# A change to a kernel

A Trainium2 kernel in Tile. Each change is traced through the code before it is run; then its result is given, and at the end why.

## The inputs

From the reference program:

~~~python
D_MODEL = 1024
BATCH = 1
SEQ = 512
DEPTH = 1
CONV_K = 4
CHUNK = 64
NORM_EPS = 1e-6
DT_MIN = 1e-3
DT_MAX = 1e-1
S5_GROUP = 16
S5_STATE = 64
S5_WIDTH = 3 * D_MODEL // 8
S5_GROUPS = S5_WIDTH // S5_GROUP
GDN_HEADS = 4
GDN_DK = 128
GDN_DV = 128
GDN_QK = GDN_HEADS * GDN_DK
GDN_WIDTH = GDN_HEADS * GDN_DV
SSD_HEAD_DIM = 64
SSD_WIDTH = D_MODEL // 2
SSD_HEADS = SSD_WIDTH // SSD_HEAD_DIM
SSD_GROUPS = 2
SSD_HPG = SSD_HEADS // SSD_GROUPS
SSD_STATE = 64
SSD_BC = SSD_GROUPS * SSD_STATE
LRU_WIDTH = D_MODEL // 2
LRU_BLOCK = 64
LRU_BLOCKS = LRU_WIDTH // LRU_BLOCK
LRU_C = 8.0
N_BRANCH = 4
BRANCH_WIDTHS = (S5_WIDTH, GDN_WIDTH, SSD_WIDTH, LRU_WIDTH)
MIX_WIDTH = sum(BRANCH_WIDTHS)
CONV_SILU_WIDTHS = (GDN_QK, GDN_QK, GDN_WIDTH, SSD_WIDTH, SSD_BC, SSD_BC)
CONV_SILU_CH = sum(CONV_SILU_WIDTHS)
CONV_CH = CONV_SILU_CH + LRU_WIDTH
REST_WIDTHS = (S5_WIDTH, GDN_HEADS, GDN_HEADS, GDN_WIDTH, SSD_WIDTH, SSD_HEADS, LRU_WIDTH, N_BRANCH * D_MODEL)
~~~

The reference program's inputs, by name, type and shape:

~~~text
x: float32 [1, 512, 1024]
c: float32 [1, 1024]
ln_mix_g: float32 [1, 1024]
ln_ffn_g: float32 [1, 1024]
ln_final_g: float32 [1024]
ada_w: float32 [1, 1024, 6144]
ada_b: float32 [1, 6144]
w_in: float32 [1, 1024, 8848]
conv_w: float32 [1, 4, 2816]
conv_b: float32 [1, 2816]
s5_lambda_re: float32 [1, 24, 64]
s5_lambda_im: float32 [1, 24, 64]
s5_log_dt: float32 [1, 24]
s5_b_re: float32 [1, 24, 64, 16]
s5_b_im: float32 [1, 24, 64, 16]
s5_c_re: float32 [1, 24, 16, 64]
s5_c_im: float32 [1, 24, 16, 64]
s5_d: float32 [1, 384]
s5_glu_w: float32 [1, 384, 384]
s5_glu_b: float32 [1, 384]
gdn_a_log: float32 [1, 4]
gdn_dt_bias: float32 [1, 4]
gdn_norm_w: float32 [1, 128]
ssd_a_log: float32 [1, 8]
ssd_dt_bias: float32 [1, 8]
ssd_d: float32 [1, 8]
ssd_norm_w: float32 [1, 512]
lru_lambda: float32 [1, 512]
lru_wr: float32 [1, 8, 64, 64]
lru_br: float32 [1, 512]
lru_wi: float32 [1, 8, 64, 64]
lru_bi: float32 [1, 512]
w_branch: float32 [1, 1920, 1024]
w_out: float32 [1, 1024, 1024]
ffn_w13: float32 [1, 1024, 5632]
ffn_w2: float32 [1, 2816, 1024]
~~~

## The kernel

This version passes the check below. Parts that the changes do not touch are left out, as marked.

~~~python
import numpy as np
from contextlib import ExitStack
import concourse.bass as bass
import concourse.tile as tile
from concourse import mybir
from concourse.masks import make_identity
F32 = mybir.dt.float32
F32R = mybir.dt.float32r
AF = mybir.ActivationFunctionType
ALU = mybir.AluOpType
AX = mybir.AxisListType
P = 128
S = 512
D = 1024
NCH = 4
FFN = 2816
NFF = FFN // P
COL = dict(q=0, k=512, v=1024, xs=1536, B=2048, C=2176, xl=2304, u=2816,
           zg=3208, zs=3720, gl=4240, gate=4752)
BROW = {0: (0, 3), 1: (384, 4), 2: (896, 4), 3: (1408, 4)}
PAR = {}
NPAR = [0, 0]
# ... lines 23 to 28 left out
GROUP = [("u", 0), ("u", 1), ("u", 2), ("k", 0), ("q", 0), ("k", 1)]
NG = len(GROUP)
TILES = [("q", 1), ("v", 0), ("v", 1)]
# ... lines 32 to 37 left out
TIDX = {k: i for i, k in enumerate(TILES)}
def tile_col(name, t):
    if name == "gate":
        return COL["gate"] + t[0] * D + t[1] * P
    return COL[name] + t * P
def build(tc, x, par, par2, gfin, adabf, ada0, ada, w_in, w_grp, w_small, gluw, lruw, wb0, wb1, wout, w13, w2, out, dbg=None):
    nc = tc.nc
    ctx = ExitStack()
    with ctx:
        _build(ctx, tc, nc, x, par, par2, gfin, adabf, ada0, ada, w_in, w_grp, w_small, gluw, lruw, wb0, wb1, wout, w13, w2, out, dbg or {})
def _build(ctx, tc, nc, x, par, par2, gfin, adabf, ada0, ada, w_in, w_grp, w_small, gluw, lruw, wb0, wb1, wout, w13, w2, out, dbg):
    V, A, G, T, SY = nc.vector, nc.scalar, nc.gpsimd, nc.tensor, nc.sync
    def pool(name, bufs=1, space=None):
        kw = {} if space is None else dict(space=space)
        return ctx.enter_context(tc.tile_pool(name=name, bufs=bufs, **kw))
# ... lines 53 to 56 left out
    def nm(s):
        uid[0] += 1
        return f"{s}_{uid[0]}"
    PS = bass.MemoryType.PSUM
    ps_st = ExitStack()
    psS = ps_st.enter_context(tc.tile_pool(name="psS", bufs=1, reuse_waits="tile", space=PS))
    psum_now = {}
    def psum_pool(key, bufs, stack, side="left"):
        psum_now[key] = (stack.enter_context(tc.tile_pool(name=nm("ps" + key), bufs=1, reuse_waits="tile", space=PS, side=side)), bufs)
    dram = pool("dram", space=bass.MemoryType.DRAM)
    def acc():
        return psA.tile([P, 512], F32, tag="acc", name=nm("acc"), bufs=2)
    def sm(key="s"):
        pl, bufs = psum_now[key]
        return pl.tile([P, 512], F32, tag="ps" + key, name=nm("ps" + key), bufs=bufs)
    ps_s, ps_g = ExitStack(), ExitStack()
    def dump(key, src):
        if key in dbg:
            SY.dma_start(out=dbg[key], in_=src)
    pts = [cst.tile([P, NPAR[k]], F32, name=f"pt{k}") for k in range(2)]
    with tc.high_priority(offset=3000000):
        SY.dma_start(out=pts[0], in_=par)
    def pv(n, i=None, w=1):
        t, o, ww = PAR[n]
        return pts[t][:, o:o + ww] if i is None else pts[t][:, o + i:o + i + w]
    ident = cst.tile([P, P], F32, name="ident")
    make_identity(nc, ident)
    onesr = cst.tile([P, P], F32R, name="onesr")
    ones = onesr.bitcast(F32)
    G.memset(ones, 1.0)
    IUr = cst.tile([P, P], F32R, name="IUr")
    IU = IUr.bitcast(F32)
    G.memset(IU, 1.0)
    SLr = cst.tile([P, P], F32R, name="SLr")
    SL = SLr.bitcast(F32)
    G.memset(SL, 1.0)
    iu_t = cst.tile([P, P], F32, name="iu_t")
    G.affine_select(iu_t, IU, [[1, P]], ALU.is_ge, 0.0, 0, -1)
    V.tensor_copy(IUr, iu_t)
    sl_t = cst.tile([P, P], F32, name="sl_t")
    G.affine_select(sl_t, SL, [[-1, P]], ALU.is_ge, 0.0, -1, 1)
    V.tensor_copy(SLr, sl_t)
    fl = lambda t: t.rearrange("p a b -> p (a b)")
    def const(v):
        t = cst.tile([P, 1], F32, name=nm("c"))
        G.memset(t, v)
        return t
# ... lines 104 to 106 left out
    id16 = cst.tile([32, 16], F32, name="id16")
    V.tensor_tensor(id16, ident[0:32, 0:16], ident[0:32, 16:32], ALU.add)
    wcount = [0]
    def weights(src, kt, cols=P, share=0):
        with tc.high_priority(offset=1000000):
            raw = wp.tile([P, kt, cols], F32, tag="raw", name=nm("raw"), bufs=3)
            SY.dma_start(out=raw, in_=src)
            hi = wp.tile([P, kt, cols], F32R, tag="whi", name=nm("whi"), bufs=2)
            lo = wp.tile([P, kt, cols], F32R, tag="wlo", name=nm("wlo"), bufs=2)
            A.copy(hi, raw)
            wcount[0] += 1
            eng = G if share and wcount[0] % share == 0 else V
            eng.tensor_tensor(lo, raw, hi.bitcast(F32), ALU.subtract)
        return hi, lo
    def split(src, hi, lo):
        A.copy(hi, src)
        V.tensor_tensor(lo, src, hi.bitcast(F32), ALU.subtract)
    def mm3(ps, whi, wlo, xhi, xlo, first, last):
        T.matmul(ps, lhsT=whi, rhs=xhi, start=first, stop=False)
        T.matmul(ps, lhsT=whi, rhs=xlo, start=False, stop=False)
        T.matmul(ps, lhsT=wlo, rhs=xhi, start=False, stop=last)
    hhi = hp.tile([P, 8, S], F32R, tag="hhi", name="hhi")
    hlo = hp.tile([P, 8, S], F32R, tag="hlo", name="hlo")
    cond = cst.tile([P, 8], F32, name="cond")
    with tc.high_priority(offset=3000000):
        A.activation(cond, pv("c"), AF.Silu)
    modT = cst.tile([P, 40], F32, name="modT")
    gtf = cst.tile([P, D], F32, name="gtf")
    gsc = cst.tile([P, 16], F32, name="gsc")
    def ada_sum(accum, raws):
        for kk, raw in enumerate(raws):
            if kk == 0:
                V.tensor_scalar(accum, raw, cond[:, 0:1], None, ALU.mult)
            else:
                V.scalar_tensor_tensor(accum, raw, cond[:, kk:kk + 1], accum, ALU.mult, ALU.add)
    def ada_piece(pc, accum):
        raws = []
        for kq in range(4):
            raw = wp.tile([P, 2, 512], F32, tag="raw", name=nm("ada"), bufs=3)
            SY.dma_start(out=raw, in_=ada[pc, kq])
            raws += [raw[:, k, :] for k in range(2)]
        ada_sum(accum, raws)
    def col_sums(ps, accum, n):
        for j in range(n):
            T.matmul(ps[:, j:j + 1], lhsT=accum[:, j * P:(j + 1) * P], rhs=ones[:, 0:1], start=True, stop=True)
    mix = ExitStack()
    mx = mix.enter_context(tc.tile_pool(name="mx", bufs=1, reuse_waits="tile"))
    xTd = dram.tile([8, P, S], F32, name="xTd")
    st_stack = ExitStack()
    st = st_stack.enter_context(tc.tile_pool(name="start", bufs=1, reuse_waits="tile"))
    sr_stack = ExitStack()
    sr = sr_stack.enter_context(tc.tile_pool(name="small", bufs=1, reuse_waits="tile", side="right"))
    def bank(tag="G"):
        return psS.tile([P, 512], F32, tag=tag, name=nm("ps" + tag), bufs=7 if tag == "G" else 1)
    with tc.high_priority(offset=2000000):
        xtok = st.tile([P, 4, D], F32, name="xtok")
        for t in range(4):
            SY.dma_start(out=xtok[:, t, :], in_=x[t * P:(t + 1) * P, :])
        wsm = sr.tile([P, 8, 16], F32, name="wsm")
        SY.dma_start(out=wsm, in_=w_small)
        ssq = cst.tile([P, 4], F32, name="ssq")
        for t in range(4):
            junk = st.tile([P, D], F32, tag="junk", name=nm("junk"))
            A.activation(junk, xtok[:, t, :], AF.Square, accum_out=ssq[:, t:t + 1])
        rst = cst.tile([P, 4], F32, name="rst")
        V.tensor_scalar(rst, ssq, 1.0 / D, 1e-6, ALU.mult, ALU.add)
        G.tensor_tensor(rst, rst, c_mh.to_broadcast([P, 4]), ALU.pow)
        xT = st.tile([P, 8, S], F32, name="xT")
        xn = st.tile([P, 8, S], F32, name="xn")
        pst = [bank() for _ in range(7)] + [bank("a")]
        for t in range(4):
            for j in range(8):
                T.transpose(pst[j][:, t * P:(t + 1) * P], xtok[:, t, j * P:(j + 1) * P], ident)
        rsb = st.tile([P, S], F32, name="rsb")
        for j in range(8):
            A.copy(xT[:, j, :], pst[j])
            if j == 0:
                psr = bank()
                for t in range(4):
                    dg = st.tile([P, P], F32, tag="dg", name=nm("dg"), bufs=2)
                    V.tensor_scalar(dg, ident, rst[:, t:t + 1], None, ALU.mult)
                    T.matmul(psr[:, t * P:(t + 1) * P], lhsT=ones, rhs=dg, start=True, stop=True)
                V.tensor_copy(rsb, psr)
        wst = sr.tile([P, 8, P], F32R, name="wst")
        G.memset(wst.bitcast(F32), 0.0)
        V.tensor_copy(wst[:, :, 0:16], wsm)
        V.tensor_tensor(wst[:, :, 16:32], wsm, wst[:, :, 0:16].bitcast(F32), ALU.subtract)
        mod2 = modT.rearrange("p (a b) -> p a b", b=8)
        adb2 = pv("adab").rearrange("p (a b) -> p a b", b=8)
        pgrp = None
        for j in range(8):
            raws = []
            for kh in range(2):
                raw = st.tile([P, 4, 256], F32, tag="adas", name=nm("adas"), bufs=4)
                SY.dma_start(out=raw, in_=ada0[j, kh])
                raws += [raw[:, k, :] for k in range(4)]
            graw = st.tile([P, NG * P], F32, tag="graw", name=nm("graw"), bufs=2)
            SY.dma_start(out=graw, in_=w_grp[j])
            ghi = st.tile([P, NG * P], F32R, tag="ghi", name=nm("ghi"), bufs=2)
            glo = st.tile([P, NG * P], F32R, tag="glo", name=nm("glo"), bufs=2)
            A.copy(ghi, graw)
            G.tensor_tensor(glo, graw, ghi.bitcast(F32), ALU.subtract)
            ac = st.tile([P, 256], F32, tag="acs", name=nm("acs"), bufs=2)
            ada_sum(ac, raws)
            psm = bank("a")
            col_sums(psm, ac, 2)
            V.tensor_tensor(mod2[:, 0:2, j], psm[:, 0:2], adb2[:, 0:2, j], ALU.add)
            V.scalar_tensor_tensor(gsc[:, j:j + 1], modT[:, 8 + j:9 + j], 1.0, pv("gmix", j), ALU.add, ALU.mult)
            V.tensor_tensor(xn[:, j, :], xT[:, j, :], rsb, ALU.mult)
            A.activation(hhi[:, j, :], xn[:, j, :], AF.Identity, bias=modT[:, j:j + 1], scale=gsc[:, j:j + 1])
            A.activation(xn[:, j, :], xn[:, j, :], AF.Identity, bias=modT[:, j:j + 1], scale=gsc[:, j:j + 1])
            V.tensor_tensor(hlo[:, j, :], xn[:, j, :], hhi[:, j, :].bitcast(F32), ALU.subtract)
            if pgrp is None:
                pgrp = [bank() for _ in range(7)]
            for i in range(NG):
                cs_ = slice(i * P, (i + 1) * P)
                mm3(pgrp[i], ghi[:, cs_], glo[:, cs_], hhi[:, j, :], hlo[:, j, :], j == 0, j == 7)
            T.matmul(pgrp[NG], lhsT=wst[:, j, :], rhs=hhi[:, j, :], start=(j == 0), stop=False)
            T.matmul(pgrp[NG], lhsT=wst[:, j, :], rhs=hlo[:, j, :], start=False, stop=(j == 7))
    with tc.high_priority(offset=1500000):
        SY.dma_start(out=pts[1], in_=par2)
    rows = cst.tile([32, S], F32, name="rows")
    with tc.high_priority(offset=500000):
        A.copy(rows, pgrp[NG][0:32, :])
    def proj(name, t):
        hi, lo = weights(w_in[TIDX[(name, t)]], 8)
        ps = acc()
        for k in range(8):
            mm3(ps, hi[:, k, :], lo[:, k, :], hhi[:, k, :], hlo[:, k, :], k == 0, k == 7)
        return ps
    def ct(shape=None):
        return mx.tile(shape or [P, S], F32, tag="ct", name=nm("ct"), bufs=4)
    def conv(name, t, dst, silu=True, ps=None):
        ps = ps or proj(name, t)
        ci = (COL[name] + t * P) // P
        y, z = ct(), ct()
        with tc.high_priority(offset=500000):
            A.copy(z, ps)
            A.activation(y, z, AF.Identity, bias=pv("cb", ci), scale=pv("cw", 4 * ci + 3))
            for s in (1, 2, 3):
# ... lines 247 to 249 left out
            src = y
            if len(dst.shape) == 3:
                src = y.rearrange("p (n w) -> p n w", n=dst.shape[1])
            SY.dma_start(out=dst, in_=src)
    def gated(name, t, dst, func):
        ps = proj(name, t)
        y = ct()
        with tc.high_priority(offset=500000):
            A.activation(y, ps, func)
            SY.dma_start(out=dst, in_=y)
    def softplus(dst, src, shape, pl, tag):
        def tl():
            return pl.tile(shape, F32, tag=tag, name=nm(tag), bufs=5)
# ... lines 263 to 277 left out
        V.tensor_scalar(n, src, 0.0, None, ALU.max)
        V.scalar_tensor_tensor(dst, e, 2.0, n, ALU.mult, ALU.add)
    d_qk = dram.tile([2, P, NCH, 2, 2, P], F32, name="d_qk")
    d_v = dram.tile([2, P, NCH, 2, P], F32, name="d_v")
    d_o = dram.tile([4, P, S], F32, name="d_o")
    d_u = dram.tile([3, P, S], F32, name="d_u")
    d_K = dram.tile([24, 16, 240], F32, name="d_K")
    d_xl = dram.tile([4, P, S], F32, name="d_xl")
    d_gl = dram.tile([4, P, S], F32, name="d_gl")
    d_xs = dram.tile([P, NCH, 6, P], F32, name="d_xs")
    d_ya = dram.tile([4, P, S], F32, name="d_ya")
    d_yd = dram.tile([4, P, S], F32, name="d_yd")
    d_yc = dram.tile([4, P, S], F32, name="d_yc")
    d_zg = dram.tile([4, P, S], F32, name="d_zg")
    d_zs = dram.tile([4, P, S], F32, name="d_zs")
    d_g = dram.tile([8, P, 4, S], F32, name="d_g")
    def mod_cols(pc):
        with tc.high_priority(offset=600000):
            ac = mx.tile([P, 512], F32, tag="ac", name=nm("ac"))
            ada_piece(pc, ac)
            ps = acc()
            col_sums(ps, ac, 4)
            V.tensor_tensor(modT[:, 16 + 4 * pc:20 + 4 * pc], ps[:, 0:4], pv("adab", 16 + 4 * pc, 4), ALU.add)
    with tc.tile_pool(name="s5p", bufs=1, reuse_waits="tile", side="right") as sp:
        def s12(n):
            return sp.tile([P, 12], F32, name=nm(n))
        MAG = 12582912.0
        def smallexp(dst, src, tl):
# ... lines 306 to 316 left out
            ki = sp.tile([P, 12], mybir.dt.int32, name="e_ki")
            V.tensor_copy(ki, k)
            V.tensor_tensor(p, p, ki.bitcast(F32), ALU.mult)
            V.tensor_scalar(k, src, -87.0, None, ALU.is_ge)
            V.tensor_tensor(dst, p, k, ALU.mult)
        dt, sg_, th, k1 = s12("s_dt"), s12("s_sg"), s12("s_th"), s12("s_k1")
        rr = s12("s_rr")
        cc = mx.tile([P, 2, 12, 16], F32, name="s_cc")
        pw = mx.tile([P, 2, 12, 9], F32, name="s_pw")
        fine = mx.tile([P, 2, 12, 8], F32, name="s_fine")
        coar = mx.tile([P, 2, 12, 8], F32, name="s_coar")
        r8 = mx.tile([P, 12], F32, name="s_r8")
# ... lines 329 to 340 left out
        PI_DN = 3.14159250259399
# ... lines 342 to 345 left out
        A.activation(cs, tmp, AF.Sin, bias=c_half_pi, scale=-1.0)
        A.activation(s2, th, AF.Sin, scale=0.5)
        em, lr, li, cr, ci = s12("s_em"), s12("s_lr"), s12("s_li"), s12("s_cr"), s12("s_ci")
        A.activation(em, sg_, AF.Tanh, scale=0.5)
        V.scalar_tensor_tensor(em, rr, 1.0, em, ALU.add, ALU.mult)
        near = sp.tile([P, 12], mybir.dt.uint8, name="s_near")
# ... lines 352 to 373 left out
        ctmp = sp.tile([P, 12, 16], F32, name="s_ctmp")
        def b16(t):
            return t.unsqueeze(2).to_broadcast([P, 12, 16])
# ... lines 377 to 384 left out
        def square(cr_, ci_):
            nx, tq = sp.tile([P, 2, 12], F32, tag="nx", name=nm("nx"), bufs=4), s12("s_tq")
            G.tensor_tensor(nx[:, 0, :], cr_, cr_, ALU.mult)
            G.tensor_tensor(tq, ci_, ci_, ALU.mult)
            G.tensor_tensor(nx[:, 0, :], nx[:, 0, :], tq, ALU.subtract)
            G.tensor_tensor(nx[:, 1, :], cr_, ci_, ALU.mult)
            G.tensor_tensor(nx[:, 1, :], nx[:, 1, :], nx[:, 1, :], ALU.add)
            return nx[:, 0, :], nx[:, 1, :]
        ptmp = sp.tile([P, 12, 4], F32, name="s_ptmp")
# ... lines 394 to 398 left out
                def b(t):
                    return t.unsqueeze(2).to_broadcast([P, 12, w])
# ... lines 401 to 423 left out
        with tc.high_priority(offset=500000):
# ... lines 425 to 427 left out
    def conv_qk(nme, t, ps=None):
        conv(nme, t, d_qk[t // 2, :, :, t % 2, "kq".index(nme), :], ps=ps)
    for i in range(3, NG):
        conv_qk(*GROUP[i], ps=pgrp[i])
    with tc.high_priority(offset=-3000):
# ... lines 433 to 436 left out
    psA = ctx.enter_context(tc.tile_pool(name="psA", bufs=1, reuse_waits="tile", space=PS))
# ... lines 438 to 442 left out
    gp = gdn_stack.enter_context(tc.tile_pool(name="gdn", bufs=1, reuse_waits="tile", side="right"))
    with tc.tile_pool(name="tok", bufs=1, reuse_waits="tile", side="right") as tk, tc.high_priority(offset=300000):
# ... lines 445 to 448 left out
        beta = gp.tile([P, NCH, 4], F32, name="beta")
        A.activation(beta, pcv[:, :, 0:4], AF.Sigmoid)
        spx = tk.tile([P, NCH, 12], F32, name="spx")
        V.tensor_tensor(spx, pcv[:, :, 4:16], pv("dtb").unsqueeze(1).to_broadcast([P, NCH, 12]), ALU.add)
        spl = gp.tile([P, NCH, 12], F32, name="spl")
        softplus(spl, spx, [P, NCH, 12], tk, "gsp")
        ea = tk.tile([P, 12], F32, name="ea")
        A.activation(ea, pv("alog"), AF.Exp)
        la = gp.tile([P, NCH, 12], F32, name="la")
        V.scalar_tensor_tensor(la, spl, -1.0, ea.unsqueeze(1).to_broadcast([P, NCH, 12]), ALU.mult, ALU.mult)
        lahr = gp.tile([P, NCH, 12], F32R, name="lahr")
        lalr = gp.tile([P, NCH, 12], F32R, name="lalr")
# ... lines 461 to 468 left out
        ecs = gp.tile([P, 3, NCH, 12], F32, name="ecs")
        A.activation(ecs.rearrange("p a n w -> p (a n w)"), pcs[:, 0:144], AF.Exp)
        nbeta = gp.tile([P, NCH, 4], F32, name="nbeta")
        V.tensor_scalar(nbeta, beta, -1.0, None, ALU.mult)
        nbe = gp.tile([P, NCH, 4], F32, name="nbe")
        V.tensor_tensor(nbe, nbeta, ecs[:, 0, :, 0:4], ALU.mult)
        dtk = spl[:, :, 4:12]
    def segsum(ps, n, w0, wn, mov, stat, pl):
        rh = pl.tile([P, wn, P], F32R, tag="rh", name=nm("rh"), bufs=2)
        rl = pl.tile([P, wn, P], F32R, tag="rl", name=nm("rl"), bufs=2)
        mb = mov.unsqueeze(1).to_broadcast([P, wn, P])
        V.tensor_tensor(rh, mb, lah[:, n, w0:w0 + wn].unsqueeze(2).to_broadcast([P, wn, P]), ALU.mult)
        for w in range(wn):
            A.activation(rl[:, w, :], mov, AF.Copy, scale=lal[:, n, w0 + w:w0 + w + 1])
        T.matmul(ps, lhsT=stat, rhs=rh.rearrange("p a b -> p (a b)"), start=True, stop=False)
        T.matmul(ps, lhsT=stat, rhs=rl.rearrange("p a b -> p (a b)"), start=False, stop=True)
# ... lines 485 to 489 left out
    scrA = dram.tile([2, 4, NCH, 2, 32, 32], F32, name="scrA")
    scrX = dram.tile([2, 4, NCH, 2, 32, 32], F32, name="scrX")
    b2 = lambda t: t.unsqueeze(2).to_broadcast([P, 2, P])
    v2 = lambda t: t.rearrange("p (h w) -> p h w", w=P)
    def gw():
        return gp.tile([P, 2, P], F32, tag="gw", name=nm("gw"), bufs=8)
    def g2(tag, b):
        return gp.tile([P, 2, 2, P], F32, tag=tag, name=nm(tag), bufs=b)
    KQ, AM, NM, UM, CF = {}, {}, {}, {}, {}
    gjunk = gp.tile([P, P], F32, name="gjunk")
    def gdn_mats(pr, n):
        h0 = 2 * pr
        kq = g2("gkq", 5)
        SY.dma_start(out=kq, in_=d_qk[pr, :, n])
        sq = gw()
        A.activation(sq, kq[:, :, 1, :], AF.Square)
        E = gw()
        ps = sm("g")
        segsum(ps[:, 0:256], n, h0, 2, IU, SLr, gp)
        A.activation(fl(E), ps[:, 0:256], AF.Exp)
        ps = sm("g")
# ... lines 511 to 513 left out
        M = g2("gM", 5)
# ... lines 515 to 517 left out
        ss = gp.tile([P, 2, 2], F32, tag="gss", name=nm("gss"), bufs=2)
# ... lines 519 to 525 left out
        cf = gp.tile([P, 5, 2], F32, tag="gcf", name=nm("gcf"), bufs=6)
        hs = slice(h0, h0 + 2)
# ... lines 528 to 532 left out
        N = gp.tile([P, 2, P], F32, tag="gN", name=nm("gN"), bufs=5)
        ps = sm("g")
# ... lines 535 to 541 left out
    def gdn_subst(pr):
        PA = gp.tile([P, 32, 32], F32, tag="PA", name=nm("PA"))
        XX = gp.tile([P, 8, 32], F32, tag="XX", name=nm("XX"))
        tm = gp.tile([P, 8, 32], F32, tag="tm", name=nm("tm"))
# ... lines 546 to 558 left out
    def gdn_invert(pr, n):
        U = gp.tile([P, 2, P], F32, tag="gU", name=nm("gU"), bufs=4)
# ... lines 561 to 564 left out
        X = gw()
        V.transpose(fl(X), fl(U))
        N = NM[n]
        for sz in (32, 64):
# ... lines 569 to 573 left out
            Z = gw()
            for o in offs:
                lo_, up_ = slice(o, o + sz), slice(o + sz, o + 2 * sz)
                for h in range(2):
                    T.matmul(zv[lo_, h, :], lhsT=N[up_, h, lo_], rhs=U[up_, h, up_], start=True, stop=True,
                             tile_position=(o + sz, o))
                A.copy(Z[lo_, :, 0:sz], zv[lo_])
                for h in range(2):
                    T.matmul(uv[lo_, h, :], lhsT=X[lo_, h, lo_], rhs=Z[lo_, h, 0:sz], start=True, stop=True,
                             tile_position=(o, o))
                    if sz == 32:
                        T.matmul(xv[up_, h, :], lhsT=Z[lo_, h, 0:sz], rhs=X[lo_, h, lo_], start=True, stop=True,
                                 tile_position=(o, o + sz))
                V.tensor_copy(U[lo_, :, up_], uv[lo_])
                if sz == 32:
                    V.tensor_copy(X[up_, :, lo_], xv[up_])
        UM[n] = U
    def gdn_step(pr, n, Sp):
        h0 = 2 * pr
        hs = slice(h0, h0 + 2)
        kq = KQ[n]
        vc = gp.tile([P, 2, P], F32, tag="gvc", name=nm("gvc"), bufs=2)
        SY.dma_start(out=vc, in_=d_v[pr, :, n])
        pvk = sm("g")
        for h in range(2):
            T.transpose(pvk[:, h * P:(h + 1) * P], vc[:, h, :], ident)
            T.transpose(pvk[:, 256 + h * P:256 + (h + 1) * P], kq[:, h, 0, :], ident)
        bv, kd = gw(), gw()
        V.tensor_tensor(bv, v2(pvk[:, 0:256]), b2(CF[n][:, 4, :]), ALU.mult)
        for h in range(2):
            A.activation(kd[:, h, :], pvk[:, 256 + h * P:256 + (h + 1) * P], AF.Copy, scale=ecs[:, 1, n, h0 + h:h0 + h + 1])
        if n:
            p1 = sm("g")
            for h in range(2):
                T.matmul(p1[:, h * P:(h + 1) * P], lhsT=kq[:, h, 0, :], rhs=Sp[:, h, :], start=True, stop=True)
                T.matmul(p1[:, 256 + h * P:256 + (h + 1) * P], lhsT=kq[:, h, 1, :], rhs=Sp[:, h, :], start=True, stop=True)
            for h in range(2):
                V.scalar_tensor_tensor(bv[:, h, :], p1[:, h * P:(h + 1) * P], CF[n][:, 3, h:h + 1], bv[:, h, :], ALU.mult, ALU.add)
        p2 = sm("g")
        for h in range(2):
            T.matmul(p2[:, h * P:(h + 1) * P], lhsT=UM[n][:, h, :], rhs=bv[:, h, :], start=True, stop=True)
        vn = gw()
        A.copy(fl(vn), p2[:, 0:256])
        Sn = None
        if n < NCH - 1:
            p5 = sm("g")
            for h in range(2):
                T.matmul(p5[:, h * P:(h + 1) * P], lhsT=kd[:, h, :], rhs=vn[:, h, :], start=True, stop=True)
            Sn = gp.tile([P, 2, P], F32, tag="gS", name=nm("gS"), bufs=2)
            if n:
                for h in range(2):
                    V.scalar_tensor_tensor(Sn[:, h, :], Sp[:, h, :], ecs[:, 2, n, h0 + h:h0 + h + 1], p5[:, h * P:(h + 1) * P], ALU.mult, ALU.add)
            else:
                A.copy(fl(Sn), p5[:, 0:256])
        p4 = sm("g")
        for h in range(2):
            T.matmul(p4[:, h * P:(h + 1) * P], lhsT=AM[n][:, h, 1, :], rhs=vn[:, h, :], start=True, stop=True)
        o = gw()
        if n:
            V.tensor_tensor(o, v2(p1[:, 256:512]), b2(ecs[:, 0, n, hs]), ALU.mult)
            V.tensor_tensor(o, v2(p4[:, 0:256]), o, ALU.add)
        else:
            V.tensor_copy(fl(o), p4[:, 0:256])
        sq = gw()
        A.activation(fl(sq), fl(o), AF.Square)
        st = gp.tile([P, 2], F32, tag="gst", name=nm("gst"), bufs=2)
        V.tensor_reduce(st, sq, AX.X, ALU.add)
# ... lines 641 to 648 left out
        for h in range(2):
            T.transpose(p4[:, 256 + h * P:256 + (h + 1) * P], o[:, h, :], ident)
        oT = gw()
        A.activation(fl(oT), p4[:, 256:512], AF.Copy, scale=pv("gnw", 0))
        SY.dma_start(out=d_o[hs, :, n * P:(n + 1) * P].rearrange("h p w -> p h w"), in_=oT)
        return Sn
    with tc.tile_pool(name="s5", bufs=1, reuse_waits="tile") as sp, tc.high_priority(offset=200000):
        def st5(tag, shape, b, name=None):
            return sp.tile(shape, F32, tag=tag, name=nm(name or tag), bufs=b)
        sbv = pv("sb").rearrange("p (i c h) -> p i c h", i=12, c=2)
        def h9(t, n):
            return t.unsqueeze(2).to_broadcast([P, 12, n, 16])
        def p9(k, n):
            return pw[:, k, :, 0:n].unsqueeze(3).to_broadcast([P, 12, n, 16])
        tmp = st5("uc", [P, 12, 9, 16], 1)
        w_ = []
        for k in range(2):
            w = st5("wm", [P, 12, 8, 16], 2)
            V.tensor_tensor(w, h9(sbv[:, :, 0, :], 8), p9(k, 8), ALU.mult)
            V.tensor_tensor(tmp[:, :, 0:8], h9(sbv[:, :, 1, :], 8), p9(1 - k, 8), ALU.mult)
            V.tensor_tensor(w, w, tmp[:, :, 0:8], ALU.add if k else ALU.subtract)
            w_.append(w)
        v_ = []
        for k in range(2):
            v = sp.tile([P, 12, 9, 16], F32, name=f"s_v{k}")
            V.tensor_tensor(v, h9(cc[:, k], 9), p9(0, 9), ALU.mult)
            V.tensor_tensor(tmp, h9(cc[:, 1 - k], 9), p9(1, 9), ALU.mult)
            V.tensor_tensor(v, v, tmp, ALU.subtract if k else ALU.add)
            v_.append(v)
        t8 = sp.tile([P, 2, 12, 8, 8], F32, name="s_t8")
        t8m = st5("uc", [P, 12, 8, 8], 1, "t8m")
        for k in range(2):
            def fb(k):
                return fine[:, k].unsqueeze(2).to_broadcast([P, 12, 8, 8])
            def cb(k):
                return coar[:, k].unsqueeze(3).to_broadcast([P, 12, 8, 8])
            V.tensor_tensor(t8[:, k], cb(0), fb(k), ALU.mult)
            V.tensor_tensor(t8m, cb(1), fb(1 - k), ALU.mult)
            V.tensor_tensor(t8[:, k], t8[:, k], t8m, ALU.add if k else ALU.subtract)
        c8_, s8_ = (t8[:, k].rearrange("p i a b -> p i (a b)") for k in range(2))
        def turn(ps, a, cols, in_, eye, row):
            if a:
                T.matmul(ps[a:a + 64, cols], lhsT=in_, rhs=eye, start=True, stop=True, tile_position=(row, a))
            else:
                T.transpose(ps[0:64, cols], in_, eye)
        uc = st5("uc", [P, 24, 4, 16], 1)
        for t in range(3):
            u = st5("e", [P, S], 4, "s_u")
            SY.dma_start(out=u, in_=d_u[t])
            uv = u.rearrange("p (c e) -> p e c", e=8)
            ps = sm()
            for e in range(8):
                a = 64 * (e // 4)
                turn(ps, a, slice((e % 4) * P, (e % 4 + 1) * P), uv[:, 7 - e, :], ident, 0)
            V.tensor_copy(uc[:, 8 * t:8 * t + 8].rearrange("p g e h -> p e g h"), ps.rearrange("p (e g h) -> p e g h", e=4, g=8))
        ug = sp.tile([P, 24, 64], F32, name="s_ug")
        for g8 in range(3):
            ps = sm()
            for g in range(8):
                for a in (0, 64):
                    turn(ps, a, slice(64 * g, 64 * g + 64), uc[a:a + 64, 8 * g8 + g].rearrange("p e h -> p (e h)"), ident[a:a + 64, a:a + 64], a)
            A.copy(ug[:, 8 * g8:8 * g8 + 8, :], ps.rearrange("p (g c) -> p g c", g=8))
        re, im = (sp.tile([P, 12, 64], F32, name="s_" + n) for n in ("re", "im"))
        for q in range(3):
            wT = []
            for k in range(2):
                ps = sm("y")
                for i in range(4):
                    T.transpose(ps[:, i * P:(i + 1) * P], w_[k][:, 4 * q + i].rearrange("p j h -> p (j h)"), ident)
                wT.append(st5("wT", [P, 4, P], 4))
                A.copy(fl(wT[k]), ps)
            ps = sm()
            xv = ps.rearrange("p (i k c) -> p i k c", i=4, k=2)
            for i in range(4):
                for k in range(2):
                    for gl in range(2):
                        gs = slice(64 * gl, 64 * gl + 64)
                        T.matmul(xv[gs, i, k, :], lhsT=wT[k][:, i, gs], rhs=ug[:, 2 * (4 * q + i) + gl, :], start=True, stop=True,
                                 tile_position=(0, 64 * gl))
            iq = slice(4 * q, 4 * q + 4)
            t1 = st5("e", [P, 4, 64], 4)
            V.tensor_tensor(re[:, iq], xv[:, :, 0, :], c8_[:, iq], ALU.mult)
            V.tensor_tensor(t1, xv[:, :, 1, :], s8_[:, iq], ALU.mult)
            V.tensor_tensor(re[:, iq], re[:, iq], t1, ALU.add)
            t1 = st5("e", [P, 4, 64], 4)
            V.tensor_tensor(im[:, iq], xv[:, :, 1, :], c8_[:, iq], ALU.mult)
            V.tensor_tensor(t1, xv[:, :, 0, :], s8_[:, iq], ALU.mult)
            V.tensor_tensor(im[:, iq], im[:, iq], t1, ALU.subtract)
            for i in range(4 * q, 4 * q + 4):
                rb = r8[:, i:i + 1].to_broadcast([P, 64])
                V.tensor_tensor_scan(re[:, i, :], rb, re[:, i, :], 0.0, ALU.mult, ALU.add)
                V.tensor_tensor_scan(im[:, i, :], rb, im[:, i, :], 0.0, ALU.mult, ALU.add)
            t1, t2 = st5("e", [P, 4, 64], 4), st5("e", [P, 4, 64], 4)
            V.tensor_tensor(t1, im[:, iq], s8_[:, iq], ALU.mult)
            V.tensor_tensor(t2, re[:, iq], s8_[:, iq], ALU.mult)
            V.tensor_tensor(re[:, iq], re[:, iq], c8_[:, iq], ALU.mult)
            V.tensor_tensor(re[:, iq], re[:, iq], t1, ALU.subtract)
            V.tensor_tensor(im[:, iq], im[:, iq], c8_[:, iq], ALU.mult)
            V.tensor_tensor(im[:, iq], im[:, iq], t2, ALU.add)
        bd = st5("wm", [P, 2, 12, 32], 2, "bd")
        G.memset(bd, 0.0)
        for gl in range(2):
            gs = slice(64 * gl, 64 * gl + 64)
            G.tensor_copy(bd[gs, :, :, 16 * gl:16 * gl + 16], sbv[gs].rearrange("p i c h -> p c i h"))
        ps = sm("y")
        for i in range(12):
            q, ti = i % 4, i // 4
            for k in range(2):
                T.matmul(ps[32 * q:32 * q + 32, ti * P:(ti + 1) * P], lhsT=bd[:, k, i, :], rhs=v_[k][:, i, 0:8].rearrange("p j h -> p (j h)"),
                         start=(k == 0), stop=(k == 1), tile_position=(0, 32 * q))
        kst = st5("e", [P, 3, P], 4, "kst")
        V.tensor_copy(fl(kst), ps[:, 0:384])
        V.tensor_tensor(kst[:, :, 0:16], kst[:, :, 0:16], pv("sdd").rearrange("p (t h) -> p t h", t=3), ALU.add)
        kz = st5("e", [P, 3, 112], 4, "kz")
        G.memset(kz, 0.0)
        dk = d_K.rearrange("(t g) h w -> (g h) t w", t=3)
        SY.dma_start(out=dk[:, :, 0:112], in_=kz)
        SY.dma_start(out=dk[:, :, 112:240], in_=kst)
        ge = {}
        for ih in range(2):
            M = st5("wm", [P, 12, P], 2, "s_M")
            for e in range(8):
                SY.dma_start(out=M[16 * e:16 * e + 16],
                             in_=d_K[12 * ih:12 * ih + 12, :, 16 * e:16 * e + P].rearrange("g h w -> h g w"))
            for gl in range(2):
                gs = slice(64 * gl, 64 * gl + 64)
                ps = sm()
                for i6 in range(6):
                    i = 6 * ih + i6
                    dst = ps[:, 64 * i6:64 * i6 + 64]
                    T.matmul(dst, lhsT=M[:, 2 * i6 + gl, :], rhs=ug[:, 2 * i + gl, :], start=True, stop=False)
                    for k, h_ in ((0, re), (1, im)):
                        T.matmul(dst[:, 1:64], lhsT=v_[k][gs, i, 1:9].rearrange("p j h -> p (j h)"), rhs=h_[gs, i, 0:63],
                                 start=False, stop=(k == 1))
                ge[ih, gl] = st5("wT", [P, 6, 64], 4, "s_ge")
                A.activation(fl(ge[ih, gl]), ps[:, 0:384], AF.Gelu_apprx_tanh)
        gc = st5("uc", [P, 4, 384], 1)
        for g8 in range(3):
            ps = sm()
            for g in range(8):
                i = (8 * g8 + g) // 2
                for a in (0, 64):
                    turn(ps, a, slice(64 * g, 64 * g + 64), ge[i // 6, g % 2][a:a + 64, i % 6, :], ident[a:a + 64, a:a + 64], a)
            for g in range(8):
                o = 16 * (8 * g8 + g)
                (V.tensor_copy if g % 2 else A.copy)(gc[:, :, o:o + 16], ps[:, 64 * g:64 * g + 64].rearrange("p (e h) -> p e h", e=4))
        gel = st5("wm", [P, 3, S], 2, "s_gel")
        for t in range(3):
            for a in range(2):
                ps = sm()
                for e in range(4):
                    T.transpose(ps[:, 64 * e:64 * e + 64], gc[64 * a:64 * a + 64, e, t * P:(t + 1) * P], ident[64 * a:64 * a + 64, 64 * a:64 * a + 64])
                (V.tensor_copy if a else A.copy)(gel[:, t, :].rearrange("p (c a e) -> p a e c", a=2, e=4)[:, a],
                                                 ps[:, 0:256].rearrange("p (e c) -> p e c", e=4))
        for m in range(3):
            gw5 = st5("wT", [P, 3, P], 4, "s_gw")
            SY.dma_start(out=gw5, in_=gluw[m])
            ps = sm()
            for k in range(3):
                T.matmul(ps, lhsT=gw5[:, k, :], rhs=gel[:, k, :], start=(k == 0), stop=(k == 2))
            sg2 = st5("e", [P, S], 4, "s_sg")
            A.activation(sg2, ps, AF.Sigmoid, bias=pv("glub", m))
            V.tensor_tensor(sg2, sg2, gel[:, m, :], ALU.mult)
            SY.dma_start(out=d_ya[m], in_=sg2)
    for t in range(4):
        conv("xl", t, d_xl[t], silu=False)
        gated("gl", t, d_gl[t], AF.Gelu_apprx_tanh)
    for t in range(2):
        conv("BC"[t], 0, d_xs[:, :, 4 + t, :])
# ... lines 818 to 821 left out
    for t in range(4):
        gated("zs", t, d_zs[t], AF.Silu)
    with tc.high_priority(offset=300000):
        for pr in range(2):
            for n in range(NCH):
# ... lines 827 to 833 left out
    with tc.tile_pool(name="lru", bufs=1, reuse_waits="tile") as lp, tc.high_priority(offset=250000):
        c8 = lp.tile([P, 4], F32, name="c8")
        nlam = lp.tile([P, 4], F32, name="nlam")
# ... lines 837 to 839 left out
        nc8 = lp.tile([P, 4], F32, name="nc8")
        V.tensor_scalar(nc8, c8, -1.0, None, ALU.mult)
        xl, r, i, th = (lp.tile([P, 4, S], F32, name="l_" + n) for n in "xrit")
        for t in range(4):
            SY.dma_start(out=xl[:, t, :], in_=d_xl[t])
            wr = lp.tile([P, 2, P], F32, tag="lw", name=nm("lw"), bufs=2)
            SY.dma_start(out=wr, in_=lruw[t])
            for k, dst, bn in ((0, r, "br"), (1, i, "bi")):
                ps = sm()
                T.matmul(ps, lhsT=wr[:, k, :], rhs=xl[:, t, :], start=True, stop=True)
                A.activation(dst[:, t, :], ps, AF.Sigmoid, bias=pv(bn, t))
        for t in range(4):
            A.activation(th[:, t, :], r[:, t, :], AF.Tanh, scale=c8[:, t:t + 1])
# ... lines 853 to 856 left out
        for t in range(4):
# ... lines 858 to 861 left out
            gg = lp.tile([P, S], F32, tag="gg", name=nm("gg"), bufs=2)
# ... lines 863 to 867 left out
    with tc.tile_pool(name="ssd", bufs=1, reuse_waits="tile") as dp, tc.high_priority(offset=150000):
        def dw(shape=None, dt=F32):
            return dp.tile(shape or [P, 4, P], dt, tag="dw", name=nm("dw"), bufs=6)
        Sp = None
        for n in range(NCH):
            tsl = slice(n * P, (n + 1) * P)
            xc = dp.tile([P, 6, P], F32, tag="dxc", name=nm("dxc"), bufs=2)
            SY.dma_start(out=xc, in_=d_xs[:, n])
            zc = dp.tile([P, 4, P], F32, tag="dzc", name=nm("dzc"), bufs=2)
# ... lines 877 to 879 left out
            for t in range(4):
                T.transpose(px[:, t * P:(t + 1) * P], xc[:, t, :], ident)
            xd = dw([P, 8, 64])
            V.tensor_tensor(xd, v8(px), b8(dtk[:, n, :]), ALU.mult)
            xdf = fl(xd)
            cb = dw([P, 3, P])
            for g in range(2):
                gs = slice(64 * g, 64 * g + 64)
                pcb = sm()
                T.matmul(pcb[:, 0:P], lhsT=Bs[gs, :], rhs=Cs[gs, :], start=True, stop=True)
                if g == 0 and n < NCH - 1:
                    T.transpose(pcb[:, P:2 * P], Bs, ident)
                    A.copy(cb[:, 2, :], pcb[:, P:2 * P])
                A.copy(cb[:, g, :], pcb[:, 0:P])
            py = sm("y")
            for g in range(2):
                ps = sm()
                segsum(ps, n, 4 + 4 * g, 4, IU, SLr, dp)
                E = dw()
                A.activation(fl(E), ps, AF.Exp)
                G.affine_select(E, E, [[0, 4], [1, P]], ALU.is_ge, 0.0, 0, -1)
                V.tensor_tensor(E, E, cb[:, g, :].unsqueeze(1).to_broadcast([P, 4, P]), ALU.mult)
                for j in range(4):
                    h = 4 * g + j
                    T.matmul(py[:, 64 * h:64 * h + 64], lhsT=E[:, j, :], rhs=xd[:, h, :], start=True, stop=True)
            yt = dw([P, 8, 64])
            ytf = fl(yt)
            if n:
                for g in range(2):
                    gs = slice(64 * g, 64 * g + 64)
                    po = sm()
                    T.matmul(po[:, 0:256], lhsT=Cs[gs, :], rhs=fl(Sp[gs]), start=True, stop=True)
                    V.tensor_tensor(yt[:, 4 * g:4 * g + 4], po[:, 0:256].rearrange("p (h w) -> p h w", h=4),
                                    ecs[:, 0, n, 4 + 4 * g:8 + 4 * g].unsqueeze(2).to_broadcast([P, 4, 64]), ALU.mult)
                V.tensor_tensor(ytf, py, ytf, ALU.add)
            else:
                A.copy(ytf, py)
            if n < NCH - 1:
                V.tensor_tensor(xd, xd, b8(ecs[:, 1, n, 4:12]), ALU.mult)
                pst = sm()
                for g in range(2):
                    T.matmul(pst[64 * g:64 * g + 64, 0:256], lhsT=cb[:, 2, 64 * g:64 * g + 64], rhs=xdf[:, 256 * g:256 * g + 256],
                             start=True, stop=True)
                Sn = dp.tile([P, 4, 64], F32, tag="dS", name=nm("dS"), bufs=2)
                pstv = pst[:, 0:256].rearrange("p (a b) -> p a b", a=4)
                if n:
                    for g in range(2):
                        gs = slice(64 * g, 64 * g + 64)
                        V.tensor_tensor(Sn[gs], Sp[gs], ecs[gs, 2, n, 4 + 4 * g:8 + 4 * g].unsqueeze(2).to_broadcast([64, 4, 64]), ALU.mult)
                    V.tensor_tensor(Sn, Sn, pstv, ALU.add)
                else:
                    V.tensor_copy(Sn, pstv)
                Sp = Sn
            pt_ = sm()
            for t in range(4):
                T.transpose(pt_[:, t * P:(t + 1) * P], ytf[:, t * P:(t + 1) * P], ident)
            yo = dw()
            for t in range(4):
# ... lines 938 to 944 left out
            rs = dp.tile([P, 1], F32, tag="drs", name=nm("drs"), bufs=2)
            V.tensor_scalar(rs, pn[:, P:P + 1], 1.0 / 512, 1e-6, ALU.mult, ALU.add)
            G.tensor_tensor(rs, rs, c_mh, ALU.pow)
            dg = dp.tile([P, P], F32, tag="ddg", name=nm("ddg"))
# ... lines 949 to 963 left out
    mhi = hp.tile([P, 8, S], F32R, tag="hhi", name="mhi")
    mlo = hp.tile([P, 8, S], F32R, tag="hlo", name="mlo")
    yps = ExitStack()
    yp = yps.enter_context(tc.tile_pool(name="yp", bufs=1, reuse_waits="tile"))
    yr = yps.enter_context(tc.tile_pool(name="yr", bufs=1, reuse_waits="tile", side="right"))
    yhi = [(yr if k < 11 else yp).tile([P, S], F32R, name=nm("yhi")) for k in range(15)]
    ylo = [(yr if k < 11 else yp).tile([P, S], F32R, name=nm("ylo")) for k in range(15)]
    with tc.high_priority(offset=100000):
        k0 = 0
        for src, kb in ((d_yd, 4), (d_ya, 3), (d_o, 4), (d_yc, 4)):
            for k in range(kb):
                y = yr.tile([P, S], F32, tag="yt", name=nm("yt"), bufs=3)
                SY.dma_start(out=y, in_=src[k])
                if src is d_o:
                    z = yr.tile([P, S], F32, tag="yt", name=nm("yt"), bufs=3)
# ... lines 979 to 982 left out
    for m in range(8):
        g = yp.tile([P, 4, S], F32, tag="yg", name=nm("yg"), bufs=2)
        SY.dma_start(out=g, in_=d_g[m])
# ... lines 986 to 1009 left out
    xk = ctx.enter_context(tc.tile_pool(name="xk", bufs=1, reuse_waits="tile", side="right"))
    x2k = xk.tile([P, 4, D], F32, name="x2k")
    x2_stack = ExitStack()
    xp = x2_stack.enter_context(tc.tile_pool(name="xp", bufs=1, reuse_waits="tile", side="right"))
    x2 = xp.tile([P, 8, S], F32, name="x2")
    sums = []
    for m in range(8):
        hi, lo = weights(wout[m], 8)
        xr = mx.tile([P, S], F32, tag="ct", name=nm("xr"), bufs=4)
        SY.dma_start(out=xr, in_=xTd[m])
        ps = acc()
# ... lines 1021 to 1023 left out
        sq = mx.tile([P, S], F32, tag="ct", name=nm("sq2"), bufs=4)
# ... lines 1025 to 1034 left out
        T.matmul(pss, lhsT=ones, rhs=sums[k], start=(k == 0), stop=(k == 1))
    rs = mx.tile([P, S], F32, tag="ct", name="rs2", bufs=4)
    A.activation(rs, pss, AF.Ln, scale=1.0 / D, bias=c_eps)
    A.activation(rs, rs, AF.Exp, scale=-0.5)
    hhi2 = hp.tile([P, 8, S], F32R, tag="hhi", name="hhi2")
    hlo2 = hp.tile([P, 8, S], F32R, tag="hlo", name="hlo2")
    for j in range(8):
        t = mx.tile([P, S], F32, tag="ct", name=nm("hn2"), bufs=4)
# ... lines 1043 to 1046 left out
        ps = sm("m")
# ... lines 1048 to 1052 left out
    fp = ctx.enter_context(tc.tile_pool(name="ffn", bufs=1, reuse_waits="tile"))
    ahi = fp.tile([P, NFF, S], F32R, name="ahi")
    alo = fp.tile([P, NFF, S], F32R, name="alo")
    gf = fp.tile([P, D], F32, name="gf")
    SY.dma_start(out=gf, in_=gfin.to_broadcast([P, D]))
    SY.dma_start(out=gtf, in_=adabf.to_broadcast([P, D]))
    for f in range(NFF):
        if f in (4, 8):
            j = f // 4 - 1
            ac = fp.tile([P, 512], F32, tag="ac", name=nm("ac"))
# ... lines 1063 to 1073 left out
        sa = fp.tile([P, S], F32, tag="sa", name=nm("sa"), bufs=2)
# ... lines 1075 to 1077 left out
    xg = hp.tile([P, 8, S], F32, tag="hhi", name="xg")
    ev = hp.tile([P, 8, S], F32, tag="hlo", name="ev")
    fss = fp.tile([P, 4, 2], F32, name="fss")
    fst = fp.tile([P, 4], F32, name="fst")
    for hf in range(2):
        pso = [sm("m") for _ in range(4)]
        def w2_part(t, kg, hi, lo):
            ts = slice(t * P, (t + 1) * P)
            for k in range(2):
                kk = 2 * kg + k
                T.matmul(pso[t], lhsT=ahi[:, kk, ts], rhs=hi[:, k, :], start=(kk == 0), stop=False)
                T.matmul(pso[t], lhsT=ahi[:, kk, ts], rhs=lo[:, k, :], start=False, stop=False)
                T.matmul(pso[t], lhsT=alo[:, kk, ts], rhs=hi[:, k, :], start=False, stop=(kk == NFF - 1))
# ... lines 1091 to 1098 left out
        cs_ = slice(512 * hf, 512 * hf + 512)
# ... lines 1100 to 1115 left out
def _layout(i):
    f = {k: np.asarray(v) for k, v in i.items()}
    A = np.ascontiguousarray
    def pc(v, n):
        return v.reshape(n, P).T
# ... lines 1121 to 1124 left out
    cols = {
        "c": pc(f["c"][0], 8), "gmix": pc(f["ln_mix_g"][0], 8), "gffn": pc(f["ln_ffn_g"][0], 8),
        "adab": pc(f["ada_b"][0], 48),
        "cw": f["conv_w"][0].reshape(4, 22, P).transpose(2, 1, 0).reshape(P, 88),
        "cb": pc(f["conv_b"][0], 22),
        "lre": pc(f["s5_lambda_re"][0].reshape(-1), 12), "lim": pc(f["s5_lambda_im"][0].reshape(-1), 12),
# ... lines 1131 to 1143 left out
    def km(w):
        return w.reshape(-1, P, w.shape[1]).transpose(1, 0, 2)
# ... lines 1146 to 1150 left out
    def split_k(w, n):
        return km(w).reshape(P, n, 8 // n, -1).transpose(1, 0, 2, 3)
# ... lines 1153 to 1171 left out
def _call(tc, a, out, dbg=None):
    build(tc, a["x"], a["par"], a["par2"], a["gfin"], a["adabf"], a["ada0"], a["ada"], a["w_in"], a["w_grp"], a["w_small"], a["gluw"],
          a["lruw"], a["wb0"], a["wb1"], a["wout"], a["w13"], a["w2"], out, dbg)
def kernel(**inputs):
# ... lines 1176 to 1180 left out
    for n, a in arrs.items():
        arrays[f"in_{n}"] = a
        aps[n] = nc.dram_tensor(f"in_{n}", a.shape, mybir.dt.from_np(a.dtype), kind="ExternalInput").ap()
    out = nc.dram_tensor("out_0_dram", (S, D), F32, kind="ExternalOutput").ap()
# ... lines 1185 to 1189 left out
~~~

## The check

Each version is built for the chip and then run in the instruction-level simulator with its race detector on. The run must end, and the outputs must be finite and agree with the reference within bounds. A version can fail by a data race, a semaphore race, a deadlock, NaN or inf, wrong values, a read of memory that it has not written, or a refusal by the build. The simulator fills memory that was never written with NaN and refuses most reads of bytes that still belong to an earlier tile. Tile gives a tile its slot at its first write; tiles of one tag take their slots in the order in which the code first writes them, while other ready work may be reordered; a deadlock over slots is found when the kernel is built.

## Change 1, to the kernel above

~~~diff
--- before.py
+++ after.py
@@ -218,11 +218,12 @@
             V.tensor_tensor(hlo[:, j, :], xn[:, j, :], hhi[:, j, :].bitcast(F32), ALU.subtract)
             if pgrp is None:
                 pgrp = [bank() for _ in range(7)]
-            for i in range(NG):
-                cs_ = slice(i * P, (i + 1) * P)
-                mm3(pgrp[i], ghi[:, cs_], glo[:, cs_], hhi[:, j, :], hlo[:, j, :], j == 0, j == 7)
-            T.matmul(pgrp[NG], lhsT=wst[:, j, :], rhs=hhi[:, j, :], start=(j == 0), stop=False)
-            T.matmul(pgrp[NG], lhsT=wst[:, j, :], rhs=hlo[:, j, :], start=False, stop=(j == 7))
+            with tc.high_priority(offset=-100000):
+                for i in range(NG):
+                    cs_ = slice(i * P, (i + 1) * P)
+                    mm3(pgrp[i], ghi[:, cs_], glo[:, cs_], hhi[:, j, :], hlo[:, j, :], j == 0, j == 7)
+                T.matmul(pgrp[NG], lhsT=wst[:, j, :], rhs=hhi[:, j, :], start=(j == 0), stop=False)
+                T.matmul(pgrp[NG], lhsT=wst[:, j, :], rhs=hlo[:, j, :], start=False, stop=(j == 7))
     with tc.high_priority(offset=1500000):
         SY.dma_start(out=pts[1], in_=par2)
     rows = cst.tile([32, S], F32, name="rows")
@@ -708,7 +709,10 @@
                 for a in (0, 64):
                     turn(ps, a, slice(64 * g, 64 * g + 64), uc[a:a + 64, 8 * g8 + g].rearrange("p e h -> p (e h)"), ident[a:a + 64, a:a + 64], a)
             A.copy(ug[:, 8 * g8:8 * g8 + 8, :], ps.rearrange("p (g c) -> p g c", g=8))
-        re, im = (sp.tile([P, 12, 64], F32, name="s_" + n) for n in ("re", "im"))
+        sre, sim = (sp.tile([P, 12, 65], F32, name="s_" + n) for n in ("re", "im"))
+        for t in (sre, sim):
+            G.memset(t[:, :, 0:1], 0.0)
+        re, im = sre[:, :, 1:65], sim[:, :, 1:65]
         for q in range(3):
             wT = []
             for k in range(2):
@@ -764,42 +768,40 @@
         dk = d_K.rearrange("(t g) h w -> (g h) t w", t=3)
         SY.dma_start(out=dk[:, :, 0:112], in_=kz)
         SY.dma_start(out=dk[:, :, 112:240], in_=kst)
-        ge = {}
+        M_ = []
         for ih in range(2):
-            M = st5("wm", [P, 12, P], 2, "s_M")
+            M_.append(st5("wm", [P, 12, P], 2, "s_M"))
             for e in range(8):
-                SY.dma_start(out=M[16 * e:16 * e + 16],
+                SY.dma_start(out=M_[ih][16 * e:16 * e + 16],
                              in_=d_K[12 * ih:12 * ih + 12, :, 16 * e:16 * e + P].rearrange("g h w -> h g w"))
+        gc = st5("uc", [P, 8, 192], 1)
+        gcv = gc.rearrange("p e (q r h) -> p q r e h", r=2, h=16)
+        for b, n in ((0, 4), (1, 2)):
             for gl in range(2):
                 gs = slice(64 * gl, 64 * gl + 64)
                 ps = sm()
-                for i6 in range(6):
-                    i = 6 * ih + i6
-                    dst = ps[:, 64 * i6:64 * i6 + 64]
-                    T.matmul(dst, lhsT=M[:, 2 * i6 + gl, :], rhs=ug[:, 2 * i + gl, :], start=True, stop=False)
-                    for k, h_ in ((0, re), (1, im)):
-                        T.matmul(dst[:, 1:64], lhsT=v_[k][gs, i, 1:9].rearrange("p j h -> p (j h)"), rhs=h_[gs, i, 0:63],
-                                 start=False, stop=(k == 1))
-                ge[ih, gl] = st5("wT", [P, 6, 64], 4, "s_ge")
-                A.activation(fl(ge[ih, gl]), ps[:, 0:384], AF.Gelu_apprx_tanh)
-        gc = st5("uc", [P, 4, 384], 1)
-        for g8 in range(3):
-            ps = sm()
-            for g in range(8):
-                i = (8 * g8 + g) // 2
-                for a in (0, 64):
-                    turn(ps, a, slice(64 * g, 64 * g + 64), ge[i // 6, g % 2][a:a + 64, i % 6, :], ident[a:a + 64, a:a + 64], a)
-            for g in range(8):
-                o = 16 * (8 * g8 + g)
-                (V.tensor_copy if g % 2 else A.copy)(gc[:, :, o:o + 16], ps[:, 64 * g:64 * g + 64].rearrange("p (e h) -> p e h", e=4))
+                for a in range(2):
+                    for q in range(n):
+                        g = (16 + 4 * a if b else 8 * a) + 2 * q + gl
+                        i = g // 2
+                        dst = ps[64 * a:64 * a + 64, q * P:(q + 1) * P]
+                        T.matmul(dst, lhsT=ug[:, g, :], rhs=M_[g // 12][:, g % 12, :], start=True, stop=False, tile_position=(0, 64 * a))
+                        for k, h_ in ((0, sre), (1, sim)):
+                            T.matmul(dst, lhsT=h_[gs, i, 0:64], rhs=v_[k][gs, i, 1:9].rearrange("p j h -> p (j h)"),
+                                     start=False, stop=(k == 1), tile_position=(64 * gl, 64 * a))
+                A.activation(gcv[:, 4 * b:4 * b + n, gl], ps[:, 0:n * P].rearrange("p (q e h) -> p q e h", q=n, e=8), AF.Gelu_apprx_tanh)
         gel = st5("wm", [P, 3, S], 2, "s_gel")
         for t in range(3):
-            for a in range(2):
-                ps = sm()
-                for e in range(4):
-                    T.transpose(ps[:, 64 * e:64 * e + 64], gc[64 * a:64 * a + 64, e, t * P:(t + 1) * P], ident[64 * a:64 * a + 64, 64 * a:64 * a + 64])
-                (V.tensor_copy if a else A.copy)(gel[:, t, :].rearrange("p (c a e) -> p a e c", a=2, e=4)[:, a],
-                                                 ps[:, 0:256].rearrange("p (e c) -> p e c", e=4))
+            ps = sm()
+            for e in range(8):
+                cols = slice(64 * e, 64 * e + 64)
+                for a in range(2):
+                    hs = slice(64 * a, 64 * a + 64)
+                    if t < 2 and a == t:
+                        T.transpose(ps[:, cols], gc[hs, e, 0:P], ident[hs, hs])
+                    elif t == 2:
+                        turn(ps, 64 * a, cols, gc[hs, e, P:192], ident[hs, hs], 64 * a)
+            (V.tensor_copy if t % 2 else A.copy)(gel[:, t, :].rearrange("p (c e) -> p e c", e=8), ps.rearrange("p (e c) -> p e c", e=8))
         for m in range(3):
             gw5 = st5("wT", [P, 3, P], 4, "s_gw")
             SY.dma_start(out=gw5, in_=gluw[m])
~~~

### Trace

1. The hunks in order.
 - Hunk 1: the group matmuls into `pgrp[0..6]` (tag "G", 7 PSUM banks) get `tc.high_priority(offset=-100000)`. Operands, flags and code order stay.
 - Hunk 2: `re`, `im` become columns 1:65 of new `sre`, `sim` `[P, 12, 65]`. Column 0 is cleared by `G.memset`.
 - Hunk 3a: both `s_M` tiles (tag "wm", bufs 2) are loaded before use, kept in `M_`.
 - Hunk 3b: S5 output matmuls swap stationary and moving operands; results land as `[64a + c, (e h)]`. The `ge` tiles (tag "wT") and their turning go. GELU writes `gc` `[P, 8, 192]` (tag "uc") directly.
 - Hunk 3c: `gel` is built with one `sm()` bank per t.

2. Hunk 1, slots. "G" tiles in code order are `pst[0..6]`, `psr`, then seven `pgrp`; "a" holds `pst[7]`, then one `psm` per j. `psr` needs `pst[0]` released by `A.copy(xT[:, 0, :], pst[0])`; the `pgrp` tiles need the remaining copies and `V.tensor_copy(rsb, psr)`. None of these reads waits on a group matmul. Could postponed matmuls close a cycle through `ghi`/`glo` (bufs 2)? Trip j=2 waits for trip 0's matmuls, which need `ghi`, `glo` of trip 0, `hhi`, `hlo` at j=0 and `wst`, all written without needing trip 2. Trip 7 waits on trip 5 alike. `adas` and `acs` free through VectorE and `col_sums`, in other banks. No cycle appears.

3. Hunk 1, accumulation. Can lower priority put trip 1 ahead of trip 0 in a bank? Both write the same `pgrp[i]` bytes, so the WAW dependency holds the order. `col_sums` may run in between, but writes bank "a", so its `start=True` clears no bits of a G bank. The Trainium skill's PSUM page limits the clear to the output's own 2 KiB bank. `A.copy(rows, pgrp[NG][0:32, :])` still depends on the last write. The nested offset's exact arithmetic affects timing only.

4. Hunk 2, values. `sre[..., 0]` is zero and `sre[..., m]` is `re[..., m-1]`. The old code added `h_[gs, i, 0:63]` into columns 1:64; the new `h_[gs, i, 0:64]` gives c=0 a zero and c=63 `re[..., 62]`. These agree. Who writes these before the matmul? Column 0 is written by `G.memset(t[:, :, 0:1], 0.0)`, 1:65 by `V.tensor_tensor(re[:, iq], ...)` for q=0,1,2, covering i=0..11. The scans use `re[:, i, :]`, 64 contiguous elements at the same address in and out. No `fl` touches the strided view. Growth is 96 bytes for the two tiles.

5. Hunk 3a, "wm" slots (6144 bytes each). Order: `w_[0]` slot 0, `w_[1]` slot 1, `bd` 0, `M_[0]` 1, `M_[1]` 0, `gel` 1. `bd` waits on the q-loop transposes of `w_[0]`; `M_[0]` on those of `w_[1]`; `M_[1]` on the 24 `bd` matmuls. Those matmuls feed `kst` and `d_K`, which the M loads need anyway. `gel` now waits for every `M_[0]` matmul; its first write needs `gc`, which follows them. Does any M matmul need `gel`? None reads it. Each M is written on all partitions: e=0..7 fills 16e..16e+15.

6. "uc" and "wT". `gc` is 8·192 = 1536 floats, as `4·384` was, below the 1728 of `tmp`. It takes the slot after `uc`, whose last readers are the turns into `ug`; these precede every new matmul through `ug`. "wT" loses four tiles; the three `gw5` follow the six `wT`, whose readers are done without needing `gw5`.

7. Hunk 3b, indices. b=0, gl=0, a=0, q=0: g=0, i=0, `M_[0][:, 0]`. Middle, b=0, gl=1, a=1, q=2: g=8+4+1=13, i=6, `M_[1][:, 1]`; the old code had ih=1, i6=0, index 2·0+1=1. Last, b=1, gl=1, a=1, q=1: g=16+4+2+1=23, i=11, `M_[1][:, 11]`. Parity of g equals gl, so `gs` selects the right state half. The first product is now ugᵀ·M, the transpose of the former Mᵀ·ug; the state products transpose the same way. Shapes: K=128, M=64, N=128, then K=64, M=64, N=128.

8. Tile positions. `(0, 64 * a)` with K=128 matches lhsT at partition 0 and output at 64a, as the q loop does. `(64 * gl, 64 * a)` matches `h_[gs]` and `v_[k][gs]` rows and the output's start; the skill's TensorE page requires just that, at 0/32/64/96. For gl=0, a=1 this is (0, 64): rows 0–63, columns 64–127, legal. Could two row tiles meet in one bank × quadrant? Within one `ps` gl is fixed, so state matmuls use a single row tile, and the K=128 matmul spans those rows too. gl=0 and gl=1 use separate `sm()` tiles.

9. Accumulation bits. For a=0, q=0 then q=1: q=1's `start=True` clears the bank's bits in quadrants 0–1, including q=0's columns. Is q=0 still open? Its k=1 matmul with `stop` is coded earlier, and the PSUM page says matmuls complete in program order. Does the scheduler preserve that code order? Tile's same-bank tracking gives two TensorE instructions queue order. The a=1 groups lie in quadrants 2–3. Each k=0 add finds its bits set by its own first matmul over the same 128 columns. Both a halves are written before the activation reads `ps[:, 0:n * P]`: 512 columns for b=0, 256 for b=1.

10. GELU destination. `gcv` index (q, r, e, h) has steps 32, 16, 192, 1. `gcv[:, 4 * b:4 * b + n, gl]` is `[P, n, 8, 16]`, matching the source view: partition plus three dims, inside the 4-D layout. Columns for b=0 are 32q+16gl+h: g=0..7 on partitions 0–63 and g=8..15 on 64–127, columns 0–127. For b=1, columns 128–191 hold g=16..19 below and 20..23 above. All 192 columns × 8 e × 128 partitions are written.

11. Hunk 3c. t=0 transposes `gc[0:64, e, 0:128]` to `[128, 64]`: channels 0..127. t=1 uses partitions 64–127 with the matching identity block: 128..255. t=2 turns a=0 into partitions 0–63 (g 16..19), a=1 through `tile_position=(64, 64)` into 64–127 (g 20..23). Those two row tiles hit different quadrants, hence no collision, and nothing accumulates across them. All 512 columns are filled for each t before the copy. `"p (c e) -> p e c"` places time 8c+e; the old placement was 8c+4a+e4 with e=4a+e4, identical.

12. Names. `ge` has no other printed reader; `re` and `im` are used only here. `t`, `n`, `b`, `hs` are rebound, but the printed later loops set their own, and `gdn_step` defines its own `hs`. The left-out parts of the gdn functions do not bear on this.

13. Weighing. No step left an open fault. The riskiest new access is the state matmul reading `h_[gs, i, 0:64]`, whose column 0 no scan writes; `G.memset(t[:, :, 0:1], 0.0)` closes it. Next is the shared-bank accumulation at new tile positions, closed by one row tile per `ps` and groups finished in turn. The forecast is that the version passes; the residue is the scheduler's treatment of the lowered priority.

Verdict before the run: it passes the check (chance of passing: 88 in 100).

### Result

The version passed the check.

## Why change 1 passed

A near version failed with a data race:

~~~text
PsumBankConflict: PSUM bank conflict (core 0): PE WRITE(pss_249_1678) and the earlier PE WRITE(pss_249_1678) both use PSUM bank 4, partitions 0-31, and nothing orders them: the earlier instruction is PE instruction #1186 and engine PE is only synchronized with PE instructions through #1174. PSUM collision: two Tensor Engine matmuls from different row tiles (stationary operands at SBUF partitions 0 and 64, tiling mode 64x64) write the same PSUM bank quadrant (partitions 0-63 and 0-63) without ordering. The PE array runs different row tiles of one tiling mode concurrently; on trn2 this is NRT error 1004 (PSUM_COLLISION) at 4 or more fp32 columns per matmul and silently wrong sums at 1-2 column [cut]
~~~

From that version to this one:

~~~diff
--- before.py
+++ after.py
@@ -776,18 +776,19 @@
                              in_=d_K[12 * ih:12 * ih + 12, :, 16 * e:16 * e + P].rearrange("g h w -> h g w"))
         gc = st5("uc", [P, 8, 192], 1)
-        for b in range(3):
-            ps = sm()
-            for a in range(2):
-                for q in range(4):
-                    g = (8 * a + 4 * b if b < 2 else 16 + 4 * a) + q
-                    i, gl = g // 2, g % 2
-                    gs = slice(64 * gl, 64 * gl + 64)
-                    dst = ps[64 * a:64 * a + 64, q * P:(q + 1) * P]
-                    T.matmul(dst, lhsT=ug[:, g, :], rhs=M_[g // 12][:, g % 12, :], start=True, stop=False, tile_position=(0, 64 * a))
-                    for k, h_ in ((0, sre), (1, sim)):
-                        T.matmul(dst, lhsT=h_[gs, i, 0:64], rhs=v_[k][gs, i, 1:9].rearrange("p j h -> p (j h)"),
-                                 start=False, stop=(k == 1), tile_position=(64 * gl, 64 * a))
-            A.activation(gc[:, :, 64 * b:64 * b + 64].rearrange("p e (g h) -> p g e h", g=4), ps.rearrange("p (g e h) -> p g e h", g=4, e=8),
-                         AF.Gelu_apprx_tanh)
+        gcv = gc.rearrange("p e (q r h) -> p q r e h", r=2, h=16)
+        for b, n in ((0, 4), (1, 2)):
+            for gl in range(2):
+                gs = slice(64 * gl, 64 * gl + 64)
+                ps = sm()
+                for a in range(2):
+                    for q in range(n):
+                        g = (16 + 4 * a if b else 8 * a) + 2 * q + gl
+                        i = g // 2
+                        dst = ps[64 * a:64 * a + 64, q * P:(q + 1) * P]
+                        T.matmul(dst, lhsT=ug[:, g, :], rhs=M_[g // 12][:, g % 12, :], start=True, stop=False, tile_position=(0, 64 * a))
+                        for k, h_ in ((0, sre), (1, sim)):
+                            T.matmul(dst, lhsT=h_[gs, i, 0:64], rhs=v_[k][gs, i, 1:9].rearrange("p j h -> p (j h)"),
+                                     start=False, stop=(k == 1), tile_position=(64 * gl, 64 * a))
+                A.activation(gcv[:, 4 * b:4 * b + n, gl], ps[:, 0:n * P].rearrange("p (q e h) -> p q e h", q=n, e=8), AF.Gelu_apprx_tanh)
         gel = st5("wm", [P, 3, S], 2, "s_gel")
         for t in range(3):
~~~

The easiest place to break is the S5 output accumulation, where the state matmuls contract over 64 rows chosen by `gs` and use `tile_position=(64 * gl, 64 * a)`. Tiles with `gl` 0 and 1 are different row tiles.

The rule is on the Trainium skill's PSUM page, and the message agrees: two TensorE writes from different row tiles of one tiling mode into one bank × quadrant may run at once and collide. Queue order does not prevent it.

The near version computed `i, gl = g // 2, g % 2` inside the `q` loop. One `ps` therefore received `gl`=0 for one `q` and `gl`=1 for the next, on the same 64 output partitions. Its message names stationary operands at partitions 0 and 64, mode 64x64, both writing partitions 0-63. That fits the `a`=0 half; the pair is likely the state matmuls of two neighbouring `q`, though the message does not name the source lines.

Here `for gl in range(2):` stands outside `ps = sm()`, so every state matmul of a bank comes from one row tile. The two `a` halves write different quadrants. `gcv[:, 4 * b:4 * b + n, gl]` then interleaves the parities back into group order.

The `t == 2` turns do use rows 0 and 64 in one bank, but write partitions 0-63 and 64-127, so they do not meet.

On a chip. No chip run of this version is shown, and a pass in the simulator leaves that open.

The trace in hindsight. The forecast was right. Step 8 decided it: it asked whether two row tiles could meet in one bank × quadrant and closed that with "Within one `ps` gl is fixed", exactly what separates this version from the near one. Step 11 put the same question to the `t == 2` turns and closed it by quadrant.

The recounts hold: 96 bytes, 24 `bd` matmuls, g=13 and g=23, 1536 against 1728 floats, 512 and 256 columns.

The pass settles, for build and simulator, the doubt in step 2 about a slot cycle and the residue in step 13. Step 3's claim that the offset's arithmetic affects timing only rested on the builder's behaviour, not on a printed line.

To carry over. When small-K matmuls with different starting partitions are packed into one PSUM tile, list the row tile and output quadrant of each; two row tiles of one tiling mode sharing a bank × quadrant need separate PSUM tiles, as grouping by `gl` gives here, or a wait or an explicit drain between them.
